# A change to a kernel

A Trainium2 kernel in raw Bass. Each change is traced through the code before it is run; then its result is given, and at the end why.

## The inputs

From the reference program:

~~~python
D_MODEL = 1024
BATCH = 1
SEQ = 256
DEPTH = 2
N_EVEN = (DEPTH + 1) // 2
N_ODD = DEPTH // 2
MEM_LEN = 256
NORM_EPS = 1e-6
MLA_HEADS = 8
MLA_NOPE = 64
MLA_ROPE = 32
MLA_QK = MLA_NOPE + MLA_ROPE
MLA_V = 64
MLA_Q_RANK = 384
MLA_KV_RANK = 256
ROPE_BASE = 10000.0
Q_BLOCK = 128
RW_HEADS = 8
RW_HEAD = 64
RW_DIM = RW_HEADS * RW_HEAD
RW_DECAY_LORA = 64
RW_AAA_LORA = 64
RW_GATE_LORA = 128
RW_LN_EPS = 64e-5
MLA_IN = MLA_Q_RANK + MLA_KV_RANK + MLA_ROPE
RW_IN = 3 * RW_DIM + RW_DECAY_LORA + RW_AAA_LORA + RW_GATE_LORA
EVEN_IN = MLA_IN + RW_IN
EVEN_MIX = MLA_HEADS * MLA_V + RW_DIM
SSM_INNER = 2 * D_MODEL
SSM_HEAD = 64
SSM_HEADS = SSM_INNER // SSM_HEAD
SSM_GROUPS = 4
SSM_STATE = 128
SSM_CONV = 4
SSM_CHUNK = 256
SSM_CONV_DIM = SSM_INNER + 2 * SSM_GROUPS * SSM_STATE
ODD_IN = SSM_INNER + SSM_CONV_DIM + SSM_HEADS
X_HEADS = 4
X_HEAD = 128
X_DIM = X_HEADS * X_HEAD
FFN_HIDDEN = -((-8 * D_MODEL) // (3 * 256)) * 256
EPS = 1e-6
CONV_WIDTH = 4
LRU_BLOCKS = 8
def setup_inputs(seed=0):
    out = dict(first_inputs(seed))
    for name, value in second_inputs(seed + 1).items():
        if name != "x":
            out[name + "_2"] = value
    return out
def setup_inputs(seed=0):
    import zlib
    import numpy as np
    out = dict(_drawn_inputs(seed))
    spreads = {}
    factors = {'mla_q_norm': 3.19,
     'mla_q_hnorm': 3.383,
     'mla_k_hnorm': 4.449,
     'xa_norm_x': 3.919,
     'xa_norm_mem': 2.769,
     'xa_q_hnorm': 3.499,
     'xa_k_hnorm': 3.944,
     'ln_mix_2': 2.69,
     'ln_ffn_2': 2.677,
     'e_lru_b_a_2': 8.0,
     'e_lru_b_i_2': 4.09,
     'e_q_norm_2': 8.0,
     'e_k_norm_2': 8.0,
     'e_sinks_2': 24.368,
     'o_out_norm_2': 21.594}
    for name, (base, spread) in spreads.items():
        noise = np.random.default_rng([zlib.crc32(name.encode()), seed]).standard_normal(out[name].shape)
        drawn = base * np.exp(spread * noise) if base else spread * noise
        out[name] = jnp.asarray(drawn.astype(out[name].dtype))
    for name, factor in factors.items():
        out[name] = (out[name] * factor).astype(out[name].dtype)
    return out
~~~

## The kernel

This version passes the check below. Parts that the changes do not touch are left out, as marked.

~~~python
from contextlib import ExitStack
import numpy as np
import concourse.bass as bass
from concourse import mybir
F32 = mybir.dt.float32
F32R = mybir.dt.float32r
I32 = mybir.dt.int32
U32 = mybir.dt.uint32
ALU = mybir.AluOpType
ACT = mybir.ActivationFunctionType
AX = mybir.AxisListType.X
P = 128
T = 256
TT = T // P
D = 1024
# ... lines 16 to 100 left out
        self.new_semaphore, self.engine, self.sem, self.count = new_semaphore, engine, None, 0
# ... lines 102 to 114 left out
def build(nc, a, out, stages=None):
    with ExitStack() as ctx:
# ... lines 117 to 143 left out
        psum = ctx.enter_context(nc.psum_tensor("banks", [P, BANKS * BANK], F32))
# ... lines 145 to 158 left out
        ident = const("ident")
        banks = [Bank(psum[:, b * BANK:(b + 1) * BANK]) for b in range(BANKS)]
# ... lines 161 to 191 left out
        V, S, M, G = (Lane(new_semaphore, n) for n in ("vector", "scalar", "tensor", "gpsimd"))
# ... lines 193 to 300 left out
        def transpose_split(src, n_k, ready, high, low, gain, gain_ready, between=None):
            for k0 in range(0, n_k, 2):
# ... lines 303 to 316 left out
                part = lambda k: bank.ap[:, (k - k0) * T:(k - k0 + 1) * T]
                @block.scalar
                def _(act):
# ... lines 320 to 322 left out
                    for k in ks:
                        if gain is None:
                            act.copy(high[:, k, :], part(k)).then_inc(*S.tick())
                        else:
                            act.activation(high[:, k, :], part(k), ACT.Identity, scale=gain[:, k:k + 1]).then_inc(*S.tick())
                rounded = S.at()
                @block.vector
                def _(dve):
# ... lines 331 to 333 left out
                    for k in ks:
                        rest = high[:, k, :].bitcast(F32)
                        if gain is None:
                            dve.tensor_tensor(low[:, k, :], part(k), rest, ALU.subtract).then_inc(*V.tick())
                        else:
                            dve.scalar_tensor_tensor(out=low[:, k, :], in0=part(k), scalar=gain[:, k:k + 1], in1=rest,
                                                     op0=ALU.mult, op1=ALU.subtract).then_inc(*V.tick())
# ... lines 341 to 440 left out
        def split_piece(view, low_view, shape, landed, after=None):
# ... lines 442 to 446 left out
            def _(act):
                for due in unseen(act, landed, piece_free[at], after):
                    act.wait_ge(*due)
                act.copy(high, view).then_inc(*S.tick())
            rounded = S.at()
            def take_rest():
                if at % 2 or not on_pool[0]:
                    @block.vector
                    def _(dve):
                        dve.wait_ge(*rounded)
                        dve.tensor_tensor(low_view, view, high.bitcast(F32), ALU.subtract).then_inc(*V.tick())
                    return V.at()
                @block.gpsimd
                def _(pool):
                    pool.wait_ge(*rounded)
                    pool.tensor_tensor(low_view, view, high.bitcast(F32), ALU.subtract).then_inc(*G.tick())
# ... lines 463 to 517 left out
        def project_few(parts, n, ready, dst, turned_sb=None):
# ... lines 519 to 531 left out
            def _(act):
                act.wait_ge(*have)
                act.copy(turned_sb[0:n, :], bank.ap[0:n, 0:T]).then_inc(*S.tick())
# ... lines 535 to 552 left out
        def copy_out(dst):
            def take(ps, mark, t, c0, n):
                flip[0] += 1
                if flip[0] % 2:
                    @block.scalar
                    def _(act):
                        act.wait_ge(*mark)
                        act.copy(dst[:, t, c0:c0 + n], ps).then_inc(*S.tick())
# ... lines 561 to 600 left out
        def rotate(x1, x2, cos, sin, shape, ready, scratch):
            a1, a2 = scratch
            @block.vector
            def _(dve):
# ... lines 605 to 612 left out
                dve.tensor_tensor(x1, x1, a1, ALU.subtract).then_inc(*V.tick())
                dve.tensor_tensor(x2, x2, a2, ALU.add).then_inc(*V.tick())
            return V.at()
        def attention(q, k, v, heads, d, dv, scale, y, ready, mask=None, causal=False, sink=None):
# ... lines 617 to 620 left out
            def turn_qk(i):
# ... lines 622 to 634 left out
                def _(act):
                    for due in unseen(act, turned, qk_used.get(i - 2)):
                        act.wait_ge(*due)
                    act.copy(qk[0:d, :], bank.ap[0:d, :]).then_inc(*S.tick())
# ... lines 639 to 682 left out
            def turn_weights(i):
# ... lines 684 to 707 left out
                def _(act):
                    for due in unseen(act, turned, pt_used.get(i - 2)):
                        act.wait_ge(*due)
                    act.copy(b["pt"], bank.ap).then_inc(*S.tick())
# ... lines 712 to 743 left out
        def paired_attention(qkv, H, KVH, N, scale, y, ready, mask, sink, during):
# ... lines 745 to 762 left out
            def turn_keys():
# ... lines 764 to 774 left out
                def _(act):
                    act.wait_ge(*turned)
                    act.copy(kT, bank.ap[:, 0:KVH * T].rearrange("p (j t) -> p j t", t=T)).then_inc(*S.tick())
                bank.free = S.at()
            def turn_queries(p):
# ... lines 780 to 789 left out
                def _(act):
# ... lines 791 to 793 left out
                    act.copy(qT[p % 2], bank.ap[:, 0:T]).then_inc(*S.tick())
# ... lines 795 to 837 left out
            def turn_weights(i):
# ... lines 839 to 860 left out
                def _(act):
# ... lines 862 to 864 left out
                    act.copy(b["pt"][:, 0:T], bank.ap[:, 0:T]).then_inc(*S.tick())
                    act.copy(b["pt"][:, T + P:2 * T], bank.ap[:, T + P:2 * T]).then_inc(*S.tick())
# ... lines 867 to 904 left out
        def invert(groups, during={}, clear=False):
# ... lines 906 to 927 left out
            for g in groups:
# ... lines 929 to 939 left out
                def _(act):
# ... lines 941 to 943 left out
                    act.copy(g["blocks"], bank.ap[:, 0:256]).then_inc(*S.tick())
                bank.free = g["have"] = S.at()
            for n, s in enumerate(LEVELS):
                for g in groups:
                    if n:
# ... lines 949 to 959 left out
                        def _(act):
                            act.wait_ge(*turned)
                            act.copy(g["blocks_t"], bank.ap[:, 0:256]).then_inc(*S.tick())
# ... lines 963 to 999 left out
            for g in groups:
# ... lines 1001 to 1011 left out
                def _(act):
# ... lines 1013 to 1015 left out
                    for b in (lower, upper):
                        act.copy(r4(g["XT"])[b, :, b], r4(bank.ap[b, 0:256])).then_inc(*S.tick())
# ... lines 1018 to 1048 left out
        def mla_and_rwkv():
# ... lines 1050 to 1100 left out
            def _(dve):
# ... lines 1102 to 1112 left out
                dve.tensor_scalar(turns, turns, ROUND, None, ALU.subtract).then_inc(*V.tick())
# ... lines 1114 to 1208 left out
        def rwkv_shift(p, have):
# ... lines 1210 to 1230 left out
            def write(par, mu):
                @block.vector
                def _(dve):
# ... lines 1234 to 1237 left out
                    dve.tensor_tensor(prev, prev, p, ALU.subtract).then_inc(*V.tick())
# ... lines 1239 to 1244 left out
        def rwkv(p, y, keep, loaded, memory_half):
# ... lines 1246 to 1339 left out
            def _(dve):
                dve.tensor_scalar(scratch, lr, 1.0, None, ALU.subtract).then_inc(*V.tick())
# ... lines 1342 to 1366 left out
            for t in range(TT):
# ... lines 1368 to 1380 left out
                def _(dve):
# ... lines 1382 to 1384 left out
                    dve.tensor_tensor(scratch[:, t, :], bank.ap, decay[:, t, :], ALU.subtract).then_inc(*V.tick())
# ... lines 1386 to 1445 left out
            for t in range(TT):
                groups = [dict(work[g], mv=work[g]["TTm"].rearrange("p (h n) -> p h n", h=4)) for g in range(2)]
                copied = []
                def turn_pair(i):
# ... lines 1450 to 1460 left out
                    def _(act):
                        for due in unseen(act, turned, idle[0], idle[1], scaled):
                            act.wait_ge(*due)
                        act.copy(tv[:, i, :], bank.ap).then_inc(*S.tick())
# ... lines 1465 to 1501 left out
                for g, w in enumerate(groups):
# ... lines 1503 to 1517 left out
                    def _(act):
                        act.wait_ge(*have)
                        act.copy(w["rhs"], bank.ap[:, 0:256]).then_inc(*S.tick())
                    bank.free = w["rhs_have"] = S.at()
                for g, w in enumerate(groups):
# ... lines 1523 to 1534 left out
                    def _(act):
                        act.wait_ge(*have)
                        act.copy(w["sa"], bank.ap[:, 0:256]).then_inc(*S.tick())
                    bank.free = w["sa_have"] = S.at()
                for g, w in enumerate(groups):
# ... lines 1540 to 1563 left out
                    def _(act):
                        act.wait_ge(*have)
                        act.copy(by_side[:, t, g], bank.ap[:, 0:256].rearrange("p (j n) -> p j n", n=N)).then_inc(*S.tick())
# ... lines 1567 to 1590 left out
            def _(dve):
# ... lines 1592 to 1598 left out
                for t in range(TT):
                    dve.tensor_tensor(yh[t], yh[t], wide(sv[:, t, :]), ALU.subtract).then_inc(*V.tick())
# ... lines 1601 to 1720 left out
        def softplus_steps(x, scratch, ready):
# ... lines 1722 to 1750 left out
            def _(dve):
                dve.wait_ge(*have)
                dve.tensor_scalar(w, w, 1.0, None, ALU.subtract).then_inc(*V.tick())
# ... lines 1754 to 1773 left out
        def mamba():
# ... lines 1775 to 1777 left out
            PER = XTILES // GR
# ... lines 1779 to 1878 left out
            def turn(c, ready):
# ... lines 1880 to 1889 left out
                def _(act):
                    act.wait_ge(*turned)
                    act.copy(xdt[:, :, c * P:(c + 1) * P], bank.ap[:, 0:T].rearrange("p (t n) -> p t n", t=TT)).then_inc(*S.tick())
                bank.free = S.at()
            scaled = {}
            def scale_group(g, ready):
                turned = S.at()
                @block.gpsimd
                def _(pool):
# ... lines 1899 to 1901 left out
                    for t in range(TT):
                        part = by_head(xdt[:, t, g * 512:(g + 1) * 512])
# ... lines 1904 to 1927 left out
            def group_products(g, ready):
# ... lines 1929 to 1937 left out
                def _(act):
# ... lines 1939 to 1941 left out
                    act.copy(cb[g % 2], bank.ap[:, 0:384]).then_inc(*S.tick())
# ... lines 1943 to 1945 left out
            def decays(p):
                b = p % 3
                @block.tensor
                def _(pe):
                    for due in unseen(pe, spread.free, cumT["ready"]):
                        pe.wait_ge(*due)
                    for e in range(2):
                        i = 2 * p + e
                        last = pe.matmul(spread.ap[:, e * T:(e + 1) * T], ident[0:NH, i:i + 1].to_broadcast([NH, P]),
# ... lines 1955 to 1958 left out
                def _(dve):
# ... lines 1960 to 1962 left out
                    for e in range(2):
                        i, s, at = 2 * p + e, seg[b][e], e * T
                        dve.scalar_tensor_tensor(out=s[:, 0:P], in0=spread.ap[:, at:at + P], scalar=cum["ap"][:, 0, i:i + 1],
                                                 in1=const("after_neg"), op0=ALU.subtract, op1=ALU.add).then_inc(*V.tick())
                        dve.tensor_scalar(s[:, P:T], spread.ap[:, at + P:at + T], cum["ap"][:, 0, i:i + 1], None,
                                          ALU.subtract).then_inc(*V.tick())
                        dve.scalar_tensor_tensor(out=s[:, T:T + P], in0=spread.ap[:, at + P:at + T],
                                                 scalar=cum["ap"][:, 1, i:i + 1], in1=const("after_neg"),
                                                 op0=ALU.subtract, op1=ALU.add).then_inc(*V.tick())
# ... lines 1972 to 1989 left out
            def head_products(p):
# ... lines 1991 to 2028 left out
                def _(dve):
                    dve.wait_ge(*squared[p])
                    dve.scalar_tensor_tensor(out=low[:, p, :], in0=z[:, p, :], scalar=g_out[:, p:p + 1],
                                             in1=high[:, p, :].bitcast(F32), op0=ALU.mult, op1=ALU.subtract).then_inc(*V.tick())
                parts_low[p] = V.at()
            silu_done = {}
            def gate_tile(n, i):
# ... lines 2036 to 2038 left out
                def _(act):
                    act.wait_ge(*mark)
                    act.copy(z[:, i, :], bank.ap[:, 0:T]).then_inc(*S.tick())
                bank.free = copied = S.at()
                if i % PER == PER - 1:
                    g = i // PER
                    @block.scalar
                    def _(act):
                        act.wait_ge(*copied)
                        part = z[:, g * PER:(g + 1) * PER, :]
                        act.activation(part, part, ACT.Silu).then_inc(*S.tick())
# ... lines 2050 to 2173 left out
        def cumulate(x, n, ready, cumT=None):
# ... lines 2175 to 2193 left out
            def _(pe):
# ... lines 2195 to 2197 left out
                for t in range(TT):
                    last = pe.transpose(bank.ap[0:n, t * P:(t + 1) * P], cum[:, t, :], ident)
# ... lines 2200 to 2207 left out
        def cross(layer):
# ... lines 2209 to 2252 left out
            for j in range(0, H, 2):
                bank = next_bank()
                @block.tensor
                def _(pe):
                    for due in unseen(pe, bank.free, keys_done):
                        pe.wait_ge(*due)
                    for i in (j, j + 1):
                        for t in range(TT):
                            at = (i - j) * T + t * P
                            last = pe.transpose(bank.ap[:, at:at + P], kv[:, t, head_cols(i)], ident)
# ... lines 2263 to 2265 left out
                def _(act):
                    act.wait_ge(*turned)
                    act.copy(kT[:, j:j + 2, :], bank.ap.rearrange("p (i t) -> p i t", t=T)).then_inc(*S.tick())
# ... lines 2269 to 2272 left out
            def turn_query(i):
# ... lines 2274 to 2276 left out
                def _(pe):
                    for due in unseen(pe, bank.free):
                        pe.wait_ge(*due)
                    for t in range(TT):
                        for due in unseen(pe, queries[t]):
                            pe.wait_ge(*due)
                        last = pe.transpose(bank.ap[:, t * P:(t + 1) * P], q[:, t, head_cols(i)], ident)
# ... lines 2284 to 2286 left out
                def _(act):
# ... lines 2288 to 2290 left out
                    act.copy(b["q"], bank.ap[:, 0:T]).then_inc(*S.tick())
                bank.free = copied[i] = S.at()
            def scores(i):
# ... lines 2294 to 2321 left out
                def _(dve):
# ... lines 2323 to 2327 left out
                    for t in range(TT):
                        dve.tensor_scalar(b["diag"][:, t * P:(t + 1) * P], ident, sm["sum"][:, t:t + 1], None,
                                          ALU.mult).then_inc(*V.tick())
                scales[i] = V.at()
            def turn_weights(i):
# ... lines 2333 to 2346 left out
                def _(act):
# ... lines 2348 to 2350 left out
                    act.copy(b["pt"], bank.ap).then_inc(*S.tick())
# ... lines 2352 to 2400 left out
        def memory_once():
# ... lines 2402 to 2412 left out
            for k0 in range(0, KD, 2):
                bank = take_bank()
                @block.tensor
                def _(pe):
                    for due in unseen(pe, bank.free, scaled):
                        pe.wait_ge(*due)
                    for k in (k0, k0 + 1):
                        for t in range(TT):
                            at = (k - k0) * T + t * P
                            last = pe.transpose(bank.ap[:, at:at + P], mem[:, t, k * P:(k + 1) * P], ident)
                    last.then_inc(*M.tick())
                turned = M.at()
                part = lambda k: bank.ap[:, (k - k0) * T:(k - k0 + 1) * T]
                @block.scalar
                def _(act):
# ... lines 2428 to 2430 left out
                    for k in (k0, k0 + 1):
                        act.activation(xT[:, k, :], part(k), ACT.Identity, scale=gains[0][:, k:k + 1]).then_inc(*S.tick())
                read = S.at()
                @block.vector
                def _(dve):
# ... lines 2436 to 2438 left out
                    for k in (k0, k0 + 1):
                        dve.tensor_scalar(memT[:, k, :], part(k), gains[1][:, k:k + 1], None, ALU.mult).then_inc(*V.tick())
                bank.free = [V.at(), S.at()]
            return S.at(), V.at()
        def memory_product(layer, half, ready, after):
            lhs = (xT, memT)[layer]
            slot, view, _, landed = load_weights(a["xa_wkv"][layer][:, half * 512:(half + 1) * 512], (P, KD, 512))
            def product(t):
# ... lines 2447 to 2455 left out
                def take():
                    @block.scalar
                    def _(act):
                        for due in unseen(act, have, after):
                            act.wait_ge(*due)
                        act.copy(memory_kv[:, layer, t, half * 512:(half + 1) * 512], bank.ap).then_inc(*S.tick())
# ... lines 2462 to 2495 left out
        def cross_front(layer):
# ... lines 2497 to 2501 left out
            def turn_half(half):
                for k0 in range(half * 4, half * 4 + 4, 2):
                    bank = take_bank()
                    @block.tensor
                    def _(pe):
                        for due in unseen(pe, bank.free, [added[t, half] for t in range(TT)]):
                            pe.wait_ge(*due)
                        for k in (k0, k0 + 1):
                            for t in range(TT):
                                at = (k - k0) * T + t * P
                                last = pe.transpose(bank.ap[:, at:at + P], h[:, t, k * P:(k + 1) * P], ident)
                        last.then_inc(*M.tick())
                    turned = M.at()
                    part = lambda k: bank.ap[:, (k - k0) * T:(k - k0 + 1) * T]
                    if k0 % 4 == 0:
                        @block.scalar
                        def _(act):
                            act.wait_ge(*turned)
                            for k in (k0, k0 + 1):
                                act.activation(xT[:, k, :], part(k), ACT.Identity, scale=g[:, k:k + 1]).then_inc(*S.tick())
                        bank.free = S.at()
                    else:
                        @block.vector
                        def _(dve):
                            dve.wait_ge(*turned)
                            for k in (k0, k0 + 1):
                                dve.tensor_scalar(xT[:, k, :], part(k), g[:, k:k + 1], None, ALU.mult).then_inc(*V.tick())
# ... lines 2529 to 2531 left out
        def ffn_front(stage, gain, src):
# ... lines 2533 to 2537 left out
            xh, xl = (in_three(place(f"x_{part}", KD * T, at + UNIT + j * KD * T)) for j, part in enumerate(("high", "low")))
# ... lines 2539 to 2542 left out
            def begin(after):
# ... lines 2544 to 2551 left out
                def _(act):
# ... lines 2553 to 2555 left out
                    for n in range(2):
                        c = slice(n * 2048, (n + 1) * 2048)
                        act.copy(high[:, c], ring[:, c]).then_inc(up_high, 1)
                @block.vector
                def _(dve):
                    for n in range(2):
                        c = slice(n * 2048, (n + 1) * 2048)
                        dve.wait_ge(up_high, n + 1)
                        dve.tensor_tensor(ring_low[:, c], ring[:, c], high[:, c].bitcast(F32), ALU.subtract).then_inc(up_low, 1)
            added, add, square = residual_sums()
            def turn_half(half):
                for k0 in range(half * 4, half * 4 + 4, 2):
                    bank = banks[k0 // 2]
                    @block.tensor
                    def _(pe):
                        for due in unseen(pe, bank.free, [added[t, half] for t in range(TT)]):
                            pe.wait_ge(*due)
                        for k in (k0, k0 + 1):
                            for t in range(TT):
                                at = (k - k0) * T + t * P
                                last = pe.transpose(bank.ap[:, at:at + P], h[:, t, k * P:(k + 1) * P], ident)
                        last.then_inc(*M.tick())
                    turned = M.at()
                    part = lambda k: bank.ap[:, (k - k0) * T:(k - k0 + 1) * T]
                    @block.scalar
                    def _(act):
# ... lines 2582 to 2584 left out
                        for k in (k0, k0 + 1):
                            act.activation(xh[:, k, :], part(k), ACT.Identity, scale=g[:, k:k + 1]).then_inc(*S.tick())
                    rounded = S.at()
                    @block.vector
                    def _(dve):
# ... lines 2590 to 2592 left out
                        for k in (k0, k0 + 1):
                            dve.scalar_tensor_tensor(out=xl[:, k, :], in0=part(k), scalar=g[:, k:k + 1], in1=xh[:, k, :].bitcast(F32),
                                                     op0=ALU.mult, op1=ALU.subtract).then_inc(*V.tick())
# ... lines 2596 to 2612 left out
        def swiglu(stage, src, n_pairs):
# ... lines 2614 to 2618 left out
            hid = [room(T) for _ in range(4)]
            hh, hl = ([split_room(f"{stage}_hidden{j}_{part}", T) for j in range(4)] for part in ("high", "low"))
# ... lines 2621 to 2624 left out
            up_done, scaled_done, silu_done, product_done, hh_done, hl_done, down_done = (
# ... lines 2626 to 2631 left out
            wg, wu, wd = ([cut(u, *part) for u in units] for part in ((0, 2048, 256), (2048, 4096, 256), (4096, 6144, D)))
            gate_w, up_w, down_w = ([(cut(high[b], *part), cut(low[b], *part)) for b in range(2)]
                                    for part in ((0, 2048, 256), (2048, 4096, 256), (4096, 6144, D)))
# ... lines 2635 to 2665 left out
            def _(pe):
# ... lines 2667 to 2685 left out
                def down(i, j, start=False, stop=False):
# ... lines 2687 to 2689 left out
                    pe.wait_ge(hl_done, i * 4 + (j + 1))
                    for t in range(TT):
                        for n in range(2):
                            rows, cols = slice(t * P, (t + 1) * P), slice(n * 512, (n + 1) * 512)
                            last = passes(pe, acc[t * 2 + n].ap, (hh[j][:, rows], hl[j][:, rows]),
                                          tuple(w[:, j % 2, cols] for w in down_w[b]), start=start, stop=stop)
                    last.then_inc(down_done, 1)
                def body(i, first, count):
                    for j in range(count):
                        up(i, first, j)
                        if first and j == 0:
                            for due in unseen(pe, rooted, banks_before[4:8]):
                                pe.wait_ge(*due)
                            for t in range(TT):
                                last = pe.matmul(acc[0].ap[:, t * P:(t + 1) * P], root[:, t:t + 1].to_broadcast([P, P]), ident,
# ... lines 2705 to 2714 left out
                pe.wait_ge(hl_done, steps)
                for t in range(TT):
                    for n in range(2):
                        rows, cols = slice(t * P, (t + 1) * P), slice(n * 512, (n + 1) * 512)
                        passes(pe, acc[t * 2 + n].ap, (hh[1][:, rows], hl[1][:, rows]),
# ... lines 2720 to 2722 left out
            def _(act):
                def up_parts(i, b):
# ... lines 2725 to 2727 left out
                    for n in range(2):
                        c = slice(n * 2048, (n + 1) * 2048)
                        act.copy(high[b][:, c], units[b][:, c]).then_inc(up_high, 1)
                def body(i, first, count):
                    for j in range(count):
# ... lines 2733 to 2740 left out
                        act.copy(hh[j], hid[j]).then_inc(hh_done, 1)
                        if j % 2 == (1 if count == 4 else 0):
                            act.wait_ge(down_landed[b], i * 16 + 16)
                            act.copy(high[b][:, 4096:6144], units[b][:, 4096:6144]).then_inc(down_high, 1)
                run(body, act)
            @block.vector
            def _(dve):
                def up_parts(i, b):
                    for n in range(2):
                        c = slice(n * 2048, (n + 1) * 2048)
                        dve.wait_ge(up_high, i * 4 + (2 * b + n + 1))
                        dve.tensor_tensor(low[b][:, c], units[b][:, c], high[b][:, c].bitcast(F32),
                                          ALU.subtract).then_inc(up_low, 1)
                def body(i, first, count):
                    for j in range(count):
# ... lines 2756 to 2769 left out
                        dve.tensor_tensor(hid[j], sg[j], up_banks[j].ap[:, T:2 * T], ALU.mult).then_inc(product_done, 1)
                        dve.wait_ge(hh_done, i * 4 + (j + 1))
                        dve.tensor_tensor(hl[j], hid[j], hh[j].bitcast(F32), ALU.subtract).then_inc(hl_done, 1)
                        if j % 2 == (1 if count == 4 else 0):
                            dve.wait_ge(down_high, i * 2 + (b + 1))
                            dve.tensor_tensor(low[b][:, 4096:6144], units[b][:, 4096:6144],
                                              high[b][:, 4096:6144].bitcast(F32), ALU.subtract).then_inc(down_low, 1)
# ... lines 2777 to 2790 left out
        def experts_by_tile():
            E, FE, C = 8, 3584, 512
            NC = FE // C
# ... lines 2794 to 2803 left out
            hh, hl = split_room("moe_hidden_high", C), split_room("moe_hidden_low", C)
# ... lines 2805 to 2813 left out
            silu, hid, y_sb = room(C), room(C), room(D)
# ... lines 2815 to 2819 left out
            names = ("hi_done", "lo_done", "sub_used", "silu_done", "hid_done", "turn_done", "hh_done", "hl_done",
# ... lines 2821 to 2855 left out
            def _(dve):
# ... lines 2857 to 2864 left out
                dve.tensor_tensor(w2, best[:, :, 1], best[:, :, 0], ALU.subtract).then_inc(*V.tick())
# ... lines 2866 to 2926 left out
            SLOTS_HERE = 7
            raw = [ring[:, s * HALF:(s + 1) * HALF] for s in range(SLOTS_HERE)]
            landed = [new_semaphore(f"moe_raw{s}_landed") for s in range(SLOTS_HERE)]
            bg, bu, bt, by0, by1, bc0, bc1, bx = (b.ap for b in banks)
            def take_low(dve, m, split_before):
# ... lines 2932 to 2934 left out
                dve.tensor_tensor(lo[:, b], piece, hi[:, b].bitcast(F32), ALU.subtract).then_inc(sems["lo_done"], 1)
            def rows_low(dve, i):
                dve.wait_ge(sems["xh_done"], i + 1)
                for n, b in enumerate((bc0, bc1)):
                    last = dve.tensor_tensor(xl[:, n * 512:(n + 1) * 512], b, xh[:, n * 512:(n + 1) * 512].bitcast(F32),
                                             ALU.subtract)
                last.then_inc(sems["xl_done"], 1)
            @block.vector
            def _(dve):
# ... lines 2944 to 2949 left out
                dve.tensor_reduce(token[:, 0:1], const("before"), AX, ALU.add).then_inc(*V.tick())
# ... lines 2951 to 2963 left out
                dve.tensor_scalar(n_tiles_cell[:, 1:2], first[:, E - 1:E], 1.0, None, ALU.subtract).then_inc(*V.tick())
                dve.tensor_tensor(base, first, tiles, ALU.subtract).then_inc(*V.tick())
# ... lines 2966 to 2977 left out
                dve.tensor_tensor(belongs, belongs, past, ALU.subtract).then_inc(*V.tick())
# ... lines 2979 to 3003 left out
                dve.tensor_tensor(slot_of, of_tiles(held), slot_of, ALU.subtract).then_inc(*V.tick())
# ... lines 3005 to 3008 left out
                dve.tensor_tensor(ahead, ahead, slot_of, ALU.subtract).then_inc(*V.tick())
# ... lines 3010 to 3021 left out
            def last_tile_on(eng):
                return eng.value_load(n_tiles_cell[0:1, 1:2], min_val=3, max_val=MAX_TILES - 1)
            G_, U_, D_ = range(3)
            pieces = [(G_, 0), (U_, 0)]
            for c in range(1, NC):
                pieces += [(G_, c), (U_, c), (D_, c - 1)]
            pieces.append((D_, NC - 1))
            SUBS = 4 * len(pieces)
            assert HALVES == 2 * len(pieces) and HALVES % SLOTS_HERE == 0
            end = {piece: 4 * n + 4 for n, piece in enumerate(pieces)}
# ... lines 3032 to 3034 left out
            def _(sp):
                for due in unseen(sp, ring_before):
                    sp.wait_ge(*due)
                def body(i, first):
                    e = 0 if first else sp.value_load(expert_row[0:1, bass.ds(i, 1)], min_val=0, max_val=E - 1)
                    for u in range(HALVES):
                        p, c = pieces[u // 2]
                        part, s = u % 2, u % SLOTS_HERE
                        if not first or u >= SLOTS_HERE:
                            sp.wait_ge(sems["lo_done"], i * SUBS + 2 * (u - SLOTS_HERE + 1))
                        w = a[("moe_gate_pieces", "moe_up_pieces", "moe_down_pieces")[p]]
                        at = (2 * c + part) * P
                        src = w[at:at + P, :] if first else w[bass.ds(e * (2 * NC * P) + at, P), :]
# ... lines 3048 to 3054 left out
            def _(pe):
# ... lines 3056 to 3061 left out
                        for t in range(TT):
                            last = pe.matmul((bc0, bc1)[k // 4][:, (k % 4) * P:(k % 4 + 1) * P], rows[:, t, k * P:(k + 1) * P],
                                             pick[:, t, :], start=(t == 0), stop=(t == TT - 1))
                    last.then_inc(sems["gather_done"], 1)
                def gather(i):
                    pe.wait_ge(sems["x_landed"], i * 16)
                    for k in range(KD):
# ... lines 3069 to 3074 stand in the diff
                            pe.wait_ge(sems["xl_done"], i + 1)
                        if p == G_ and not (first and c == 0):
                            pe.wait_ge(sems["silu_done"], i * NC + c)
                        if p == U_ and not (first and c == 0):
                            pe.wait_ge(sems["hid_done"], i * NC + c)
# ... lines 3080 to 3088 stand in the diff
                                f = slice(s * P, (s + 1) * P)
                                wh, wl = (w[:, b].rearrange("p (n c) -> p n c", n=2) for w in (hi, lo))
                                for half in range(2):
                                    last = passes(pe, (by0, by1)[half], (hh[:, f], hl[:, f]), (wh[:, half], wl[:, half]),
                                                  start=(c == 0 and s == 0), stop=(c == NC - 1 and s == 3))
                            else:
                                wh, wl = (w[:, b].rearrange("p (k c) -> p k c", k=2) for w in (hi, lo))
                                for k2 in range(2):
                                    k = slice((2 * s + k2) * P, (2 * s + k2 + 1) * P)
# ... lines 3098 to 3103 stand in the diff
                        if p == U_ and c == 3:
                            pe.wait_ge(sems["pick_done"], i + 1)
                            pe.wait_ge(sems["index_done"], i + 1)
# ... lines 3107 to 3120 stand in the diff
                first_rows()
                body(0, True)
                with pe.Fori(1, tiles_on(pe)) as i:
                    body(i, False)
            @block.scalar
            def _(act):
                def rows_high(i):
                    act.wait_ge(sems["gather_done"], i + 1)
                    for n, b in enumerate((bc0, bc1)):
                        last = act.copy(xh[:, n * 512:(n + 1) * 512], b)
                    last.then_inc(sems["xh_done"], 1)
                def y_out(i):
                    act.wait_ge(sems["sub_used"], i * SUBS + SUBS)
                    act.wait_ge(sems["index_kept"], i + 1)
# ... lines 3135 to 3144 stand in the diff
                            act.wait_ge(landed[u % SLOTS_HERE], i * (16 * HALVES // SLOTS_HERE) + 16 * (u // SLOTS_HERE + 1))
                        if not (first and m < NB):
                            act.wait_ge(sems["sub_used"], i * SUBS + m - NB + 1)
                        act.copy(hi[:, b * 1024:(b + 1) * 1024], piece).then_inc(sems["hi_done"], 1)
                        if m == 5 and not first:
                            y_out(i - 1)
                        if m == NB - 1 and first:
                            rows_high(0)
                        for cc in range(NC):
                            if m == end[G_, cc] + 3:
                                act.wait_ge(sems["sub_used"], i * SUBS + end[G_, cc])
                                if not (first and cc == 0):
                                    act.wait_ge(sems["hid_done"], i * NC + cc)
# ... lines 3158 to 3165 stand in the diff
                for due in unseen(act, before_moe):
# ... lines 3167 to 3181 stand in the diff
                            take_index(0)
                            dve.wait_ge(sems["index_done"], 1)
                        for cc in range(NC):
                            if m == end[U_, cc] + 3:
                                dve.wait_ge(sems["sub_used"], i * SUBS + end[U_, cc])
                                dve.wait_ge(sems["silu_done"], i * NC + cc + 1)
                                if not (first and cc == 0):
                                    dve.wait_ge(sems["turn_done"], i * NC + cc)
# ... lines 3190 to 3197 stand in the diff
                                dve.tensor_scalar(carried[:, t, 1:2], const("ones")[:, 0:1], gate_of[:, t, bass.ds(i + 1, 1)],
                                                  None, ALU.mult)
                                last = dve.tensor_scalar(pick[:, t, :], const("ramp"), slot_of[:, t, bass.ds(i + 1, 1)],
                                                         None, ALU.is_equal)
                            last.then_inc(sems["pick_done"], 1)
                        if m == end[U_, 3] + 6:
                            dve.wait_ge(sems["sum_landed"], i * 16 + 16)
                            dve.tensor_copy(index_now, index_next)
                            dve.tensor_copy(gate_now, gate_next).then_inc(sems["index_kept"], 1)
                            dve.wait_ge(sems["index_kept"], i + 1)
                            if not first:
                                dve.wait_ge(sems["x_landed"], i * 16)
                            take_index(i + 1)
                        if m == end[U_, NC - 1] + 5:
                            rows_low(dve, i + 1)
                dve.wait_ge(*before_moe)
# ... lines 3214 to 3219 stand in the diff
                def released_after(n):
                    if n is not None:
                        pool.wait_ge(sems["released"], n)
                    pool.tensor_tensor(released, ones_col, ones_col, ALU.mult).then_inc(sems["released"], 1)
                def fetch(i, before):
                    pool.wait_ge(sems["index_done"], i + 1)
                    released_after(before)
# ... lines 3227 to 3243 left out
                last = last_tile_on(pool)
# ... lines 3245 to 3397 left out
        def deltanet():
# ... lines 3399 to 3504 left out
            def normalise(i):
# ... lines 3506 to 3508 left out
                def _(pe):
# ... lines 3510 to 3512 left out
                    for t in range(TT):
                        last = pe.matmul(bank.ap[:, t * P:(t + 1) * P], r[:, i, t:t + 1].to_broadcast([P, P]), ident,
                                         start=True, stop=True)
                    if i >= 8:
                        last = pe.transpose(bank.ap[:, T:T + P], done[b][:, 0:P], ident)
# ... lines 3518 to 3532 left out
            def turn(i):
# ... lines 3534 to 3536 left out
                def _(pe):
# ... lines 3538 to 3540 left out
                    for t in range(TT):
                        last = pe.transpose(bank.ap[:, t * P:(t + 1) * P], done[b][:, t * P:(t + 1) * P], ident)
# ... lines 3543 to 3545 left out
                def _(act):
                    act.wait_ge(*turned)
                    act.copy(v[:, :, (i - 16) * P:(i - 15) * P], bank.ap[:, 0:T].rearrange("p (t n) -> p t n", t=TT)).then_inc(*S.tick())
                bank.free = S.at()
            marks = {}
            def decays():
# ... lines 3552 to 3586 left out
                def _(dve):
# ... lines 3588 to 3590 left out
                    dve.tensor_tensor(to_end, bank.ap[:, 2 * H:4 * H].rearrange("p (t h) -> p t h", t=TT), cum,
                                      ALU.subtract).then_inc(*V.tick())
# ... lines 3593 to 3688 left out
            for t in range(TT):
                tok = slice(t * P, (t + 1) * P)
                groups = [dict(work[g], hs=range(4 * g, 4 * g + 4), cols=slice(4 * g * N, 4 * (g + 1) * N)) for g in range(2)]
                for g, w in enumerate(groups):
                    bank = take_bank()
                    @block.tensor
                    def _(pe):
                        for due in unseen(pe, bank.free, marks["rows"]):
                            pe.wait_ge(*due)
                        for j, i in enumerate(w["hs"]):
                            last = pe.matmul(bank.ap[:, j * P:(j + 1) * P], cum[:, t, i:i + 1].to_broadcast([P, P]), ident,
# ... lines 3700 to 3703 left out
                    def _(dve):
                        for due in unseen(dve, have, idle[g]):
                            dve.wait_ge(*due)
                        for j, i in enumerate(w["hs"]):
                            c = slice(j * P, (j + 1) * P)
                            dve.scalar_tensor_tensor(out=w["DT"][:, c], in0=bank.ap[:, c], scalar=cum[:, t, i:i + 1],
                                                     in1=const("after_neg"), op0=ALU.subtract,
# ... lines 3711 to 3724 left out
                for w in groups:
                    bk, bq, bb = take_bank(), take_bank(), take_bank()
                    @block.tensor
                    def _(pe):
                        for due in unseen(pe, bk.free, bq.free, bb.free, conv_have):
                            pe.wait_ge(*due)
                        for j, i in enumerate(w["hs"]):
# ... lines 3732 to 3734 left out
                            last = pe.matmul(bb.ap[:, c], beta[:, t, i:i + 1].to_broadcast([P, P]), ident, start=True, stop=True)
# ... lines 3736 to 3763 left out
                for g, w in enumerate(groups):
# ... lines 3765 to 3767 left out
                    def _(dve):
                        for due in unseen(dve, w.get("read"), idle[g]):
                            dve.wait_ge(*due)
                        if t:
# ... lines 3772 to 3774 left out
                            dve.tensor_tensor(w["rhs"], vt, w["rhs"], ALU.subtract).then_inc(*V.tick())
# ... lines 3776 to 3794 left out
                    def _(act):
                        for due in unseen(act, have, idle[g]):
                            act.wait_ge(*due)
                        act.copy(w["new"], bank.ap).then_inc(*S.tick())
                    bank.free = w["solved"] = S.at()
                for g, w in enumerate(groups):
# ... lines 3801 to 3819 left out
                    def _(act):
                        act.wait_ge(*have)
                        act.copy(y[:, t, cols], bo.ap).then_inc(*S.tick())
                        if not t:
                            act.copy(state[:, cols], bs.ap).then_inc(*S.tick())
# ... lines 3825 to 3890 left out
        last = [lane.at() for lane in (V, S, M, G) if lane.count]
# ... lines 3892 to 3913 left out
~~~

## The check

Each version is built for the chip and then run in the instruction-level simulator with its race detector on. The run must end, and the outputs must be finite and agree with the reference within bounds. A version can fail by a data race, a semaphore race, a deadlock, NaN or inf, wrong values, a read of memory that it has not written, or a refusal by the build. The simulator fills memory that was never written with NaN and refuses most reads of bytes that still belong to an earlier tile.

## Change 1, to the kernel above

~~~diff
--- before.py
+++ after.py
@@ -3069,6 +3069,13 @@
                         last = pe.transpose((bc0, bc1)[k // 4][:, (k % 4) * P:(k % 4 + 1) * P],
                                             x_tile[:, k * P:(k + 1) * P], ident)
                     last.then_inc(sems["gather_done"], 1)
+                def turn_hidden(i, first, c):
+                    pe.wait_ge(sems["hid_done"], i * NC + c + 1)
+                    if not (first and c == 0):
+                        pe.wait_ge(sems["hl_done"], i * (NC + 1) + c)
+                    for s in range(4):
+                        last = pe.transpose(bt[:, s * P:(s + 1) * P], hid[:, s * P:(s + 1) * P], ident)
+                    last.then_inc(sems["turn_done"], 1)
                 def body(i, first):
                     for n, (p, c) in enumerate(pieces):
                         if p == G_ and c == 0:
@@ -3080,9 +3087,11 @@
                         if p == D_ and c == 0 and not first:
                             pe.wait_ge(sems["y_done"], i)
                         if p == D_:
-                            pe.wait_ge(sems["hl_done"], i * NC + c + 1)
+                            pe.wait_ge(sems["hl_done"], i * (NC + 1) + c + 1)
                         for s in range(4):
                             m = 4 * n + s
+                            if p == D_ and c == NC - 1 and s == 2:
+                                pe.wait_ge(sems["hl_done"], i * (NC + 1) + NC + 1)
                             b = slice((m % NB) * 1024, (m % NB) * 1024 + 1024)
                             pe.wait_ge(sems["lo_done"], i * SUBS + m + 1)
                             if p == D_:
@@ -3098,6 +3107,8 @@
                                     last = passes(pe, (bg, bu)[p], (xh[:, k], xl[:, k]), (wh[:, k2], wl[:, k2]),
                                                   start=(s == 0 and k2 == 0), stop=(s == 3 and k2 == 1))
                             last.then_inc(sems["sub_used"], 1)
+                            if p == D_ and c == NC - 2 and s == 1:
+                                turn_hidden(i, first, NC - 1)
                             if first and m == NB - 1:
                                 pe.wait_ge(*before_moe)
                                 tokens()
@@ -3107,14 +3118,8 @@
                             tokens()
                         if p == U_ and c == NC - 1:
                             gather(i + 1)
-                        if (p == G_ and c) or (p == D_ and c == NC - 2):
-                            ct = c - 1 if p == G_ else NC - 1
-                            pe.wait_ge(sems["hid_done"], i * NC + ct + 1)
-                            if not (first and ct == 0):
-                                pe.wait_ge(sems["hl_done"], i * NC + ct)
-                            for s in range(4):
-                                last = pe.transpose(bt[:, s * P:(s + 1) * P], hid[:, s * P:(s + 1) * P], ident)
-                            last.then_inc(sems["turn_done"], 1)
+                        if p == G_ and c:
+                            turn_hidden(i, first, c - 1)
                 for due in unseen(pe, banks_before):
                     pe.wait_ge(*due)
                 pe.wait_ge(*first_picked)
@@ -3135,10 +3140,16 @@
                     act.wait_ge(sems["sum_landed"], i * 16 + 16)
                     act.activation(y_sb[:, 0:512], by0, ACT.Identity, scale=gate_now)
                     act.activation(y_sb[:, 512:1024], by1, ACT.Identity, scale=gate_now).then_inc(sems["y_done"], 1)
+                def second_half_high(i):
+                    act.wait_ge(sems["sub_used"], i * SUBS + end[D_, NC - 2])
+                    act.wait_ge(sems["hl_done"], i * (NC + 1) + NC)
+                    act.copy(hh[:, C // 2:], bt[:, C // 2:]).then_inc(sems["hh_done"], 1)
                 def body(i, first):
                     for m in range(SUBS):
                         p, c = pieces[m // 4]
                         b = m % NB
+                        if m == 1 and not first:
+                            second_half_high(i - 1)
                         u = m // 2
                         piece = raw[u % SLOTS_HERE][:, (m % 2) * 1024:(m % 2 + 1) * 1024]
                         if m % 2 == 0:
@@ -3158,8 +3169,9 @@
                                 act.activation(silu, bg, ACT.Silu).then_inc(sems["silu_done"], 1)
                             turned_at = end[G_, cc + 1] + 4 if cc < NC - 1 else SUBS - 1
                             if m == turned_at:
+                                part = slice(0, C) if cc < NC - 1 else slice(0, C // 2)
                                 act.wait_ge(sems["turn_done"], i * NC + cc + 1)
-                                act.copy(hh, bt).then_inc(sems["hh_done"], 1)
+                                act.copy(hh[:, part], bt[:, part]).then_inc(sems["hh_done"], 1)
                         if m == end[U_, NC - 1] + 5:
                             rows_high(i + 1)
                 body(0, True)
@@ -3167,15 +3179,22 @@
                     act.wait_ge(*due)
                 with act.Fori(1, tiles_on(act)) as i:
                     body(i, False)
-                y_out(last_tile_on(act))
+                last_tile = last_tile_on(act)
+                second_half_high(last_tile)
+                y_out(last_tile)
             @block.vector
             def _(dve):
                 def take_index(i):
                     dve.wait_ge(sems["tokens_done"], i + 1)
                     dve.tensor_copy(index_next, told[:, 0:1])
                     dve.tensor_copy(gate_next, told[:, 1:2]).then_inc(sems["index_done"], 1)
+                def second_half_low(i):
+                    dve.wait_ge(sems["hh_done"], i * (NC + 1) + NC + 1)
+                    dve.tensor_tensor(hl[:, C // 2:], bt[:, C // 2:], hh[:, C // 2:].bitcast(F32), ALU.subtract).then_inc(sems["hl_done"], 1)
                 def body(i, first):
                     for m in range(SUBS):
+                        if m == 1 and not first:
+                            second_half_low(i - 1)
                         if not (first and m < NB):
                             take_low(dve, m, i * SUBS)
                         if first and m == NB + 2:
@@ -3190,8 +3209,9 @@
                                 dve.tensor_tensor(hid, silu, bu, ALU.mult).then_inc(sems["hid_done"], 1)
                             turned_at = end[G_, cc + 1] + 4 if cc < NC - 1 else SUBS - 1
                             if m == turned_at:
-                                dve.wait_ge(sems["hh_done"], i * NC + cc + 1)
-                                dve.tensor_tensor(hl, bt, hh.bitcast(F32), ALU.subtract).then_inc(sems["hl_done"], 1)
+                                part = slice(0, C) if cc < NC - 1 else slice(0, C // 2)
+                                dve.wait_ge(sems["hh_done"], i * (NC + 1) + cc + 1)
+                                dve.tensor_tensor(hl[:, part], bt[:, part], hh[:, part].bitcast(F32), ALU.subtract).then_inc(sems["hl_done"], 1)
                         if m == end[U_, 2] + 6:
                             dve.wait_ge(sems["tokens_done"], i + 1)
                             for t in range(TT):
@@ -3214,6 +3234,7 @@
                 body(0, True)
                 with dve.Fori(1, tiles_on(dve)) as i:
                     body(i, False)
+                second_half_low(last_tile_on(dve))
                 dve.memset(hid[:, 0:1], 0.0).then_inc(*V.tick())
             @block.gpsimd
             def _(pool):
~~~

### Trace

**1. Hunks.**
- PE gains `turn_hidden(i, first, c)`: waits on `hid_done` and `hl_done`, four transposes of `hid` into bank `bt`, then `turn_done`.
- D_ pieces wait on `hl_done` at stride NC+1; D6 waits again at s == 2.
- After sub s == 1 of piece (D_, NC-2), PE calls `turn_hidden(i, first, NC - 1)`. The old call after the whole piece goes; the `G_ and c` call stays.
- ACT gains `second_half_high`, run at m == 1 of the next tile. Its copy of the last chunk at m == SUBS-1 shrinks to `hh[:, 0:256]`. After the loop it also runs for the last tile.
- DVE gains `second_half_low`, likewise; `hl` writes use `part`, and `hh_done` waits use stride NC+1. A new `last_tile_on(dve)` follows the loop.

**2. Numbers.** NC = 3584/512 = 7. Pieces: G0=0, U0=1, Gc=3c-1, Uc=3c, Dc=3c+4 up to D5=19, D6=20. There are 21 pieces, so SUBS = 84. end[G6]=72, end[U6]=76, end[D5]=80. D5 covers m=76..79 and D6 covers 80..83. The early transpose falls after m=77.

**3. Semaphore counts.** ACT raises `hh_done` for chunks 0..5 at m = end[G,cc+1]+4 (chunk 0 at 16, chunk 5 at 76), for chunk 6's first half at 83, and for its second half at m=1 of the next tile: eight per tile. DVE raises `hl_done` at the same places. In tile 0, D0 waits 1, D5 waits 6, D6 waits 7 and then 8. In tile 1, D0 waits 8+1. DVE waits `hh_done` at 8i+cc+1 and 8i+8. Every printed use carries the new stride. `turn_done` and `hid_done` remain at seven per tile.

**4. Can PE overwrite `bt` while it is read?** For chunk 6 the wait is `hl_done >= 8i+6`, which is chunk 5's `hl`, the last reader of the old contents. ACT's read of `bt` precedes that through `hh_done`. For chunk 0 of tile i the wait is 8i, the previous tile's second half. Tile 0 chunk 0 has no earlier turn in this loop. Chunks 1..5 wait 8i+c. Closed by `pe.wait_ge(sems["hl_done"], i * (NC + 1) + c)`.

**5. Does the early turn let ACT overwrite `hh` under D5?** The old turn followed all of D5, so `turn_done` covered every read. The new one covers only s=0,1, which read `f` = 0:128 and 128:256. ACT at m=83 writes `slice(0, C // 2)`, exactly those columns. The Trainium skill's tensor engine page states that matmuls start and complete in program order, so the transpose's increment follows those reads. DVE's write to the same half of `hl` follows through `hh_done`.

The second half is still read by m=78 and 79. `second_half_high` waits `sub_used` at 84i+80, which is m=79's increment. `second_half_low` inherits that order through `hh_done`. No overlap remains.

**6. Do ACT and DVE meet in bank `bt`?** The Trainium skill's PSUM page makes two engines on one bank and quadrant an error, disjoint columns and reads included. The halves share a bank, so column separation alone would not suffice. ACT's second copy waits `hl_done >= 8i+7`, DVE's first-half read. DVE's second read waits `hh_done >= 8i+8`. PE's next write to `bt` waits 8(i+1). The three engines alternate.

**7. Can the early turn deadlock?** PE after m=77 has `sub_used` at 78 and needs `hid_done` 7, issued by DVE at m=79. Before that, DVE needs ACT's split 79, which needs `sub_used >= 80-NB`. NB is not printed, but the old code had PE stopped at 80 subs until ACT passed m=83, requiring 84-NB <= 80, so NB >= 4. Then 80-NB <= 76, already reached.

DVE's product also needs `sub_used` 76, `silu_done` 7 (ACT at m=75) and `turn_done` 6 (after G6): all earlier. Chunk 5's `hl` is at DVE m=76, before m=79. No cycle here.

**8. Can the split wait deadlock across tiles?** PE reaches D6 with `hl_done` 8i+7, from DVE m=83; ACT needs at most 80 subs for that. PE runs m=80,81 and stops at s=2 with 82 subs done, needing 8i+8.

ACT must finish m=0 of tile i+1: `sub_used >= 84i+85-NB`, at most 81 above 84i. Then at m=1 `second_half_high` comes before that sub's copy; its waits, 80 and 8i+7, are met. DVE's `take_low` for m=0 needs ACT's split 0, then its m=1 helper runs before `take_low(1)`. `y_out(i-1)`, which needs all 84 subs, comes later at m=5.

SP for u=0 needs `lo_done` 72 above the old tile's base, so the landing is not blocked. PE's wait for `lo_done` 83 and 84 is met by DVE m=82,83.

**9. Tile 0 and the last tile.** Tile 0's second half is done by the first loop trip. ACT waits only `before_moe` between, which PE already waits on at m == NB-1. `min_val=3` on the last tile index gives at least three trips. Last: ACT calls `second_half_high(last_tile)` and only then `y_out(last_tile)`; DVE calls `second_half_low(...)` after its loop. All indices are n-1, matching the final trip. DVE's extra load reads a cell that DVE filled at `n_tiles_cell[:, 1:2]` before tile work; the intervening waits are left out.

**10. Does `hid` or the next `hh` suffer?** The next tile's first product waits `turn_done >= 7(i+1)`, chunk 6's transposes. DVE's closing memset of `hid` comes after first-half `hl`, which waited `hh_done`, which waited `turn_done`. Chunk 0's full `hh` copy in tile i+1 waits its own `turn_done`, issued by PE after D6 of tile i. Safe in order.

**11. Values and operands.** D6 s=2,3 read columns 256:512 of `hh` and `hl` after 8i+8, so no half is stale. Accumulation in `by0`/`by1` is interrupted only by transposes into `bt`, another bank, so their flags do not clear it. `hl` subtraction takes one PSUM input and one SBUF input, which the PSUM page allows. Slices are 256 columns on both sides, dtypes as before. `tokens()` names its bank in left-out lines; its calls did not move.

**12. Weighing.** The riskiest new access is ACT's write of `hh[:, C // 2:]` while D5 may still be reading; `act.wait_ge(sems["sub_used"], i * SUBS + end[D_, NC - 2])` closes it. The cross-tile wait cycle is the next risk, and m=1 placement with NB >= 4 clears it. No fault stands in the printed lines; the forecast is a pass.

Verdict before the run: it passes the check (chance of passing: 86 in 100).

### Result

The version passed the check. It also gave the right result on a Trainium2 chip.

## Why change 1 passed

A near version failed with a data race:

~~~text
PsumBankConflict: PSUM bank conflict (core 0): Activation READ(banks) and the earlier DVE READ(banks) both use PSUM bank 2, partitions 0-31, and nothing orders them: the earlier instruction is DVE instruction #1708 and engine Activation is only synchronized with DVE instructions through #1701.
Prior Instruction I-20156 : DVE TensorTensor wait:S[moe_hh_done]>=7 out=[dt.float32r@moe_hidden_low_17002_set:[[512, 128], [1, 256]]] in=[dt.float32@banks_set+1024:[[4096, 128], [1, 256]], dt.float32@moe_hidden_high_17001_set:[[512, 128], [1, 256]]] op=AluOpType.subtract  update:S[moe_hl_done]++1
[cut]
~~~

From that version to this one:

~~~diff
--- before.py
+++ after.py
@@ -3143,4 +3143,5 @@
                 def second_half_high(i):
                     act.wait_ge(sems["sub_used"], i * SUBS + end[D_, NC - 2])
+                    act.wait_ge(sems["hl_done"], i * (NC + 1) + NC)
                     act.copy(hh[:, C // 2:], bt[:, C // 2:]).then_inc(sems["hh_done"], 1)
                 def body(i, first):
~~~

Cutting chunk 6's copy in two leaves ACT and DVE reading different columns of one PSUM bank, `bt`. At m = 83 DVE reads `bt[:, part]`, columns 0:256; at m = 1 of the next tile ACT reads `bt[:, C // 2:]`, columns 256:512.

The Trainium skill's PSUM page decides it: two engines on one bank and quadrant collide, disjoint columns and two reads included. `act.wait_ge(sems["hl_done"], i * (NC + 1) + NC)` closes it. With NC = 7 it waits for 8i + 7: six increments for chunks 0 to 5 and one for chunk 6's first half, so that DVE read has completed.

The near version lacks only this line. Its message names I-20156, waiting `S[moe_hh_done]>=7`, a 256-column DVE read in bank 2: tile 0's first-half subtract. The cut message does not print the ACT instruction; likely it is `second_half_high(0)`. The remaining `sub_used` wait, 80 for tile 0, ends D5, and PE asks for `hl_done` 7 only afterwards, at D6, so it does not order that subtract.

The other direction is held by DVE's `hh_done` wait for 8i + 8, and PE's next turn by `hl_done` 8(i + 1).

The trace in hindsight. The forecast was right. Step 6 decided it: it refused column separation as protection and named the `hl_done >= 8i+7` wait that the near version lacks.

Step 11 is false in "interrupted only by transposes into `bt`": from D0 to D6 the sums in `by0`/`by1` are also interleaved with gate and up matmuls into `bg` and `bu` and gather work in `bc0`/`bc1`. Those are other banks, so its conclusion stands.

Steps 7 and 8 inferred NB >= 4, as NB is not printed; step 9 leaned on left-out waits and on the unprinted trip count of `tiles_on`; step 11 left the bank of `tokens()` open. The pass, on the simulator and on the chip, settles these doubts for this input.

To carry over. When a copy out of a PSUM bank is split so that two engines read different columns, check that a semaphore orders every pair of those reads: distinct columns of one bank and quadrant still collide, and a wait on the matmul that used the buffer may not cover the other engine's read.
